# A change to a kernel

A Trainium2 kernel in raw Bass. Each change is traced through the code before it is run; then its result is given, and at the end why.

## The inputs

From the reference program:

~~~python
D_MODEL = 1024
BATCH = 1
SEQ = 256
DEPTH = 1
HEAD_DIM = 64
HEADS_PER_GROUP = 8
ATTN_GROUPS = ((128, 1), (512, 4), (2048, 16))
N_GROUPS = len(ATTN_GROUPS)
N_ATTN_HEADS = N_GROUPS * HEADS_PER_GROUP
ATTN_WIDTH = HEADS_PER_GROUP * HEAD_DIM
QKV_WIDTH = N_GROUPS * 3 * ATTN_WIDTH
BLOCK = 128
POOL_WINDOWS = (2, 4, 8, 16)
POOL_GROUPS = len(POOL_WINDOWS)
POOL_WIDTH = D_MODEL // 2
PGW = POOL_WIDTH // POOL_GROUPS
NUM_BUCKETS = 32
MAX_DISTANCE = 2048
EPS = 1e-6
SPLIT_SIZES = (QKV_WIDTH, ATTN_WIDTH, POOL_WIDTH, POOL_WIDTH, D_MODEL, D_MODEL)
SPLIT_POINTS = (QKV_WIDTH,
                QKV_WIDTH + ATTN_WIDTH,
                QKV_WIDTH + ATTN_WIDTH + POOL_WIDTH,
                QKV_WIDTH + ATTN_WIDTH + 2 * POOL_WIDTH,
                QKV_WIDTH + ATTN_WIDTH + 2 * POOL_WIDTH + D_MODEL)
IN_WIDTH = QKV_WIDTH + ATTN_WIDTH + 2 * POOL_WIDTH + 2 * D_MODEL
DEPTH_2 = 2
GRID_W = 64
CTX_LEN = 256
MIX_HALF = D_MODEL // 2
RET_HEADS = 4
def setup_inputs(seed=0):
    out = dict(first_inputs(seed))
    for name, value in second_inputs(seed + 1).items():
        if name != "x":
            out[name + "_2"] = value
    return out
def setup_inputs(seed=0):
    import zlib
    import numpy as np
    out = dict(_drawn_inputs(seed))
    spreads = {}
    factors = {'norm_g': 3.026,
     'b_ada': 8.0,
     'ev_gla_gk_b_2': 8.0,
     'ev_gla_norm_g_2': 28.425,
     'od_sink_2': 35.451}
    for name, (base, spread) in spreads.items():
        noise = np.random.default_rng([zlib.crc32(name.encode()), seed]).standard_normal(out[name].shape)
        drawn = base * np.exp(spread * noise) if base else spread * noise
        out[name] = __import__('jax').numpy.asarray(drawn.astype(out[name].dtype))
    for name, factor in factors.items():
        out[name] = (out[name] * factor).astype(out[name].dtype)
    return out
~~~

## The kernel

This version passes the check below. Parts that the changes do not touch are left out, as marked.

~~~python
import math
from contextlib import ExitStack
import numpy as np
import concourse.bass as bass
from concourse import mybir
P = 128
D = 1024
KT = D // P
S = 256
NT = S // P
HEADS, HD, GROUPS = 8, 64, 3
DILS = (1, 4, 16)
# ... lines 13 to 15 left out
RH, DK, DV = 4, 64, 128
RANK, TAU = 16, 16.0
CH = 64
QH, KVH, AHD = 16, 4, 64
# ... lines 20 to 22 left out
UC = 256
W_IN, EV_IN = 8192, 3104
RAW, SPL, LEAD, GSP, GSA, GSB = 2, 4, 3, 8, 3, 2
# ... lines 26 to 55 left out
    half = AHD // 2
# ... lines 57 to 91 left out
def build(nc, a, out, cst, at, keep, scratch):
# ... lines 93 to 95 left out
    with ctx:
        sems = {}
        def sem(name):
            if name not in sems:
                sems[name] = ctx.enter_context(nc.semaphore(name))
            return sems[name]
        def sb(name, shape, dt=f32, where=ctx):
            return where.enter_context(nc.sbuf_tensor(name, shape, dt))
        def flat(t):
            return t[tuple([slice(None)] * len(t.shape))] if len(t.shape) == 2 else \
                t.rearrange({3: "p a b -> p (a b)", 4: "p a b c -> p (a b c)"}[len(t.shape)])
# ... lines 107 to 112 left out
        mod = sb("mod", [P, 24 + 4 * 48])
        aff = sb("aff", [P, 8, KT])
# ... lines 115 to 120 left out
        whi = [sb(f"whi{i}", [P, KT * UC], f32r) for i in range(SPL)]
        wlo = [sb(f"wlo{i}", [P, KT * UC], f32r) for i in range(SPL)]
        bank = [ctx.enter_context(nc.psum_tensor(f"bank{i}", [P, 512], f32)) for i in range(8)]
        def const(name, rows=P):
            o, n = at[name]
            return C[0:rows, o:o + n]
        ident, anti = const("ident"), const("anti")
        xres = sb("xres", [P, NT, D])
        A = ExitStack()
        graw_a = [sb(f"graw_a{i}", [P, 2, 512], where=A) for i in range(GSA)]
        sb("shift_h", [P, 16], where=A)
        h_hi, h_lo = [sb(n, [P, KT, S], f32r, A) for n in ("h_hi", "h_lo")]
        mz_hi, mz_lo = [sb(n, [P, 4, S], f32r, A) for n in ("mz_hi", "mz_lo")]
        sb("shift_za", [P, 16], where=A)
        za = sb("za", [P, NT, 512], where=A)
# ... lines 136 to 138 left out
        trA = [flat(t) for t in probT]
# ... lines 140 to 147 left out
            line = sb("line", [HEADS, GROUPS, 384], where=e)
        with ExitStack() as e:
# ... lines 150 to 157 stand in the diff
        with ExitStack() as e:
            qT = sb("qT", [P, GROUPS, 4, S], where=e)
# ... lines 160 to 169 stand in the diff
        graw_both = sb("graw_b", [P, GSB, 2, 512], where=B)
        graw_b = [graw_both[:, i] for i in range(GSB)]
        lrow = graw_both.rearrange("p i a b -> p i (a b)")
        sb("shift_a", [P, 16], where=B)
        a_hi, a_lo = [sb(n, [P, KT, T], f32r, B) for n in ("a_hi", "a_lo")]
        sb("shift_tr", [P, 16], where=B)
        trB = [sb(f"trB{i}", [P, T], where=B) for i in range(2)]
# ... lines 177 to 188 stand in the diff
                la = sb("la", [P, 4, 512], where=e2)
            kv = sb("kv", [P, 8, DV], where=e)
            sp = sb("sp", [P, 8, DV], where=e)
            dec = sb("dec", [P, 4, 8], where=e)
# ... lines 193 to 198 stand in the diff
            Y = sb("Y", [P, 4, D], where=e)
            bns = sb("bns", [P, 4, 4, 6], where=e)
            bna = sb("bna", [P, 4, 8], where=e)
            with ExitStack() as e2:
                cres = sb("cres", [P, 2, D], where=e2)
                sb("shift_m", [P, 16], where=e2)
                m_hi, m_lo = [sb(n, [P, KT, T], f32r, e2) for n in ("m_hi", "m_lo")]
# ... lines 206 to 224 left out
        trh = [trB[i // 2][:, (i % 2) * S:(i % 2 + 1) * S] for i in range(4)]
# ... lines 226 to 232 left out
        def add(w, c0, cols, banks, kt=KT, k0=0):
            units.append((block(w, k0, kt, c0, cols), kt, cols, banks))
        w_in = a["w_in"][0]
        ATT = GROUPS * 3 * 512
        for c0 in (ATT + 512, ATT + 768, ATT + 1024, ATT + 1280):
            add(w_in, c0, UC, 1)
        for c0 in range(0, ATT + 512, UC):
# ... lines 240 to 246 stand in the diff
            add(a["w_out"][0], c0, UC, 1)
# ... lines 248 to 254 stand in the diff
        for c0 in range(0, D, UC):
            add(a["ev_w_out_2"][0], c0, UC, 2)
        U_M0 = len(units)
# ... lines 258 to 266 left out
        for c0 in range(0, D, UC):
            add(qkv, c0, UC, 1)
        U_OD = len(units)
        for c0 in range(0, D, UC):
# ... lines 271 to 277 left out
        before = [0]
# ... lines 279 to 281 left out
        place = {}
        def in_halves(u0, n):
            for j in range(n):
                for s in range(2):
# ... lines 286 to 291 stand in the diff
        in_halves(U_QKV, 2)
        vblocks = [(a["w_ada"][0], 4 * n, n, [(0, 4 * n)]) for n in range(6)]
        M0, M0C, M1, M1C = 24, 72, 120, 168
# ... lines 295 to 301 left out
        steps = [(qt, h) for qt in range(NT) for h in range(HEADS)]
# ... lines 303 to 313 stand in the diff
        RES = [0, 9, 13, 18, 22]
        be = before[U_EVO]
        ROW_BANKS = {2: (6, 7, (be + 2) % 4, (be + 3) % 4), 3: (4, 5, 6, 7), 4: (2, 3), 5: (4, 5)}
        TILES = 4
        def at_(v, r, per):
            return v if r is None else v + r * per
        def taken(eng, b):
            eng.wait_ge(free[b % 4], b // 4 + 1)
        def normalised(eng, call, i):
            eng.wait_ge(ln_odd if i % 2 else ln_even, call + 1)
        def all_taken(eng, b):
            for i in range(min(4, b)):
                taken(eng, b - 1 - i)
# ... lines 327 to 330 left out
        gemv_done, gemv_row, aff_done = sem("gemv_done"), sem("gemv_row"), sem("aff_done")
        hi_done, lo_done, tile_done = sem("hi_done"), sem("lo_done"), sem("tile_done")
        free = [sem(f"bank_free{i}") for i in range(4)]
        vsum, red_done, mod_done = sem("vsum"), sem("red_done"), sem("mod_done")
        filled = sem("filled")
        tr_full, tr_tmp, tr_hi, tr_lo = sem("tr_full"), sem("tr_tmp"), sem("tr_hi"), sem("tr_lo")
        vchain = sem("vector_chain")
        vec_t, vec_c, cvec_done = sem("vec_t"), sem("vec_c"), sem("cvec_done")
        line_mm, line_done, line_out, strip_full = sem("line_mm"), sem("line_done"), sem("line_out"), [sem("strip_full0"), sem("strip_full1")]
        sq_sum, root, x_scaled = sem("sq_sum"), sem("root"), sem("x_scaled")
        mz_part = sem("mz_part")
# ... lines 342 to 347 stand in the diff
        z_mm, la_done, lg_done = sem("z_mm"), sem("la_done"), sem("lg_done")
        bc_mm, ex_done, qk_done, kt_mm, kir_done, kv_mm, kv_done, s_mm, sc_done, sp_done, o_mm, ss_done, gy_done = \
            [sem(n) for n in ("bc_mm", "ex_done", "qk_done", "kt_mm", "kir_done", "kv_mm", "kv_done", "s_mm",
                              "sc_done", "sp_done", "o_mm", "ss_done", "gy_done")]
        achain, y_scaled = sem("act_chain"), sem("y_scaled")
        ln_var, ln_root, ln_inv, ln_even, ln_odd = [sem(n) for n in ("ln_var", "ln_root", "ln_inv", "ln_even", "ln_odd")]
        sq_done, hid_hi, hid_lo = sem("sq_done"), sem("hid_hi"), sem("hid_lo")
# ... lines 355 to 378 left out
        def _(sp_):
# ... lines 380 to 388 left out
            for q in range(PRE_Q):
                load_quarter(sp_, q)
                if q == 1:
                    sp_.dma_start(xres[:, :, :], a["x"][0].rearrange("(m p) n -> p m n", p=P)).then_inc(load_x, 16)
# ... lines 393 to 403 stand in the diff
                sp_.dma_start(gkw[d * RANK:(d + 1) * RANK, cs], a["ev_gla_gk_w_2"][0, d]).then_inc(load_gk, 16)
                sp_.dma_start(gkw[2 * RANK:2 * RANK + 1, cs], a["ev_gla_gk_b_2"][0, d:d + 1]).then_inc(load_gk, 16)
# ... lines 406 to 412 stand in the diff
            def ln_rows(l, s):
# ... lines 414 to 420 stand in the diff
            for u in range(U_EVO + LEAD + 1, U_M0):
# ... lines 422 to 451 left out
        def _(pool):
# ... lines 453 to 480 left out
            pool.wait_ge(at_s, len(steps))
# ... lines 482 to 488 stand in the diff
                load_q(q)
# ... lines 490 to 523 left out
        def _(pe):
# ... lines 525 to 555 left out
            def col_half(u, c0, hi, lo, b, part=(0, 1), t0=None):
                wh, wl = [w[u % SPL][:, :].rearrange("p (k n) -> p k n", k=KT) for w in (whi, wlo)]
                pe.wait_ge(lo_done, u + 1)
                pe.wait_ge(free[b % 4], b // 4)
                for n in part:
                    o = bank[b % 4][:, n * S:(n + 1) * S]
                    for k in range(KT):
                        if t0 is not None and n == 0:
                            pe.wait_ge(tr_lo, t0 + k + 1)
                        for i, (w, x) in enumerate(((wh, hi), (wl, hi), (wh, lo))):
                            mm = nc.tensor.matmul(o, w[:, k, n * P:(n + 1) * P], x[:, k, c0:c0 + S],
                                                  start=(k == 0 and i == 0), stop=(k == KT - 1 and i == 2))
                if 1 in part:
                    mm.then_inc(tile_done, 1)
            def row_half(u, s, hi, lo, part=(0, 1), ready=None):
                b = place[u, s]
                wh, wl = [w[u % SPL][:, :].rearrange("p (k n) -> p k n", k=KT) for w in (whi, wlo)]
                pe.wait_ge(lo_done, u + 1)
                pe.wait_ge(free[b % 4], b // 4)
                for n in part:
# ... lines 576 to 595 stand in the diff
                    gemv_turn(21)
                row_half(u0 + 1, 1, hi, lo)
                pe.wait_ge(mod_done, blocks)
# ... lines 599 to 668 left out
            def gemv_turn(n, b=6):
                pe.wait_ge(gemv_row, n + 1)
                vecs = vblocks[n][3]
                v0, nv, c0 = vecs[0][0], len(vecs), 256 + 4 * n if n < 4 else 0
                if n >= 4:
                    pe.wait_ge(mod_done, n)
                for s_ in range(2):
                    mm = nc.tensor.matmul(bank[b][:, c0 + s_:c0 + s_ + 4 * nv - 1:2],
                                          acc[:, (n % 2) * 256 + s_ * P:(n % 2) * 256 + (s_ + 1) * P],
                                          const("sel")[:, 2 * v0:2 * v0 + 2 * nv], start=True, stop=True)
                mm.then_inc(red_done, 1)
            gq = [PRE_Q]
            def quarters(n):
                for _ in range(n):
                    gemv(gq[0])
                    gq[0] += 1
# ... lines 685 to 792 left out
            for n, (qt, h) in enumerate(steps):
# ... lines 794 to 801 left out
                if qt:
                    prob_transposes(n, 1)
                    if more:
                        logits(n + 1, (2,))
# ... lines 806 to 832 stand in the diff
                for i in range(TILES):
# ... lines 834 to 876 left out
            def heads(first):
                head_sums(first)
                for hd in range(first, first + RH):
# ... lines 880 to 917 stand in the diff
            for u in range(U_EVO + 1, U_M0):
# ... lines 919 to 973 left out
            pe.wait_ge(rowb_done, 3)
            loop_reduce(2, lambda v, per: v)
            mlp(*M0_ARGS, range(3, 8), 0, hid=HID_FIRST)
# ... lines 977 to 983 stand in the diff
            row_half(U_LAST + 3, 0, m_hi, m_lo)
# ... lines 985 to 993 left out
                mm.then_inc(kq_t, 1)
# ... lines 995 to 1005 stand in the diff
                    row_unit(u, a_hi, a_lo, range(NT, TILES), before[u])
# ... lines 1007 to 1068 left out
        def _(act):
            def split_hi(u):
                if u >= len(units):
                    return
                _, kt, cols, _b = units[u]
                act.wait_ge(raw_full[u % RAW], 16 * (u // RAW + 1))
                if u >= SPL:
                    act.wait_ge(tile_done, freed[u - SPL])
                nc.scalar.activation(whi[u % SPL][:, 0:kt * cols], raw[u % RAW][:, 0:kt * cols], ACT.Copy).then_inc(hi_done, 1)
            def transposed_hi(t0, kts, T, hi, tmp):
                for kt in range(kts):
                    t = t0 + kt
                    act.wait_ge(tr_tmp, t + 1)
                    nc.scalar.activation(hi[:, kt, 0:T], tmp[t % 2][:, 0:T], ACT.Copy).then_inc(tr_hi, 1)
            def take(b):
                act.wait_ge(tile_done, b + 1)
                return bank[b % 4]
# ... lines 1086 to 1104 left out
            def gemv_take(n):
                act.wait_ge(gemv_done, 4 * n + 4)
                if n >= 2:
                    act.wait_ge(red_done, n - 1)
                nc.scalar.activation(acc[:, (n % 2) * 256:(n % 2 + 1) * 256], bank[1 + 6 * (n % 2) if n < 4 else 7][:, 0:256],
                                     ACT.Copy).then_inc(gemv_row, 1)
# ... lines 1111 to 1162 left out
            for n, (qt, h) in enumerate(steps):
# ... lines 1164 to 1172 left out
                    gate_unit(n // 2 - 1)
                if n % 2 == 0:
# ... lines 1175 to 1187 stand in the diff
            i.then_inc(sq_sum, 1)
            act.wait_ge(sq_sum, 3)
            nc.scalar.activation(stat[:, 2:4], stat[:, 0:2], ACT.Sqrt, bias=stat[:, 40:41], scale=1.0 / D).then_inc(root, 1)
            link = Count()
# ... lines 1192 to 1224 stand in the diff
                                act.wait_ge(o_mm, RH)
                            src = take(b + n)
                            for hh in range(2):
                                for half in range(2):
                                    last = nc.scalar.activation(qd[64 * half:64 * half + 64, 2 * n + hh, :],
                                                                src[64 * hh:64 * hh + 64, :], ACT.Copy,
                                                                scale=1.0 if group else DK ** -0.5)
# ... lines 1232 to 1265 left out
            def head_out(hd):
# ... lines 1267 to 1273 left out
                                                accum_out=ssq[:, 0, i, col:col + 1])
# ... lines 1275 to 1280 stand in the diff
                    if hd < 4 * g + 4:
# ... lines 1282 to 1285 left out
                cs = slice(4 - 4 * g, 8 - 4 * g)
# ... lines 1287 to 1293 stand in the diff
            gemv_take(21)
            def norm_part(call, y0, r0):
                act.wait_ge(ln_var, call + 1)
                nc.scalar.activation(bna[:, y0:y0 + 2, 2], bna[:, y0:y0 + 2, 1], ACT.Sqrt, bias=stat[:, 41:42]).then_inc(ln_root, 1)
                act.wait_ge(ln_inv, call + 1)
# ... lines 1299 to 1318 stand in the diff
                split_hi(nxt + 1)
# ... lines 1320 to 1454 left out
        def _(dve):
            chain = Count()
            def link(ins):
                ins.then_inc(vchain, 1)
                chain.up()
                dve.wait_ge(vchain, chain.at())
            def split_lo(u):
                if u >= len(units):
                    return
                _, kt, cols, _b = units[u]
                s, n = u % SPL, kt * cols
                dve.wait_ge(hi_done, u + 1)
                if u >= SPL:
                    dve.wait_ge(tile_done, freed[u - SPL])
                nc.vector.tensor_tensor(wlo[s][:, 0:n], raw[u % RAW][:, 0:n], bf(whi[s], n), ALU.subtract).then_inc(lo_done, 1)
            def take(b):
                dve.wait_ge(tile_done, b + 1)
                return bank[b % 4]
            def take_mod(n, b=6):
                dve.wait_ge(red_done, n + 1)
                b0 = vblocks[n][1]
                for i, (_cv, col) in enumerate(vblocks[n][3]):
                    last = nc.vector.tensor_tensor(mod[:, col:col + 4], bank[b][:, 4 * i:4 * i + 4], biasT[:, b0:b0 + 4], ALU.add)
                last.then_inc(mod_done, 1)
# ... lines 1479 to 1566 left out
            for n, (qt, h) in enumerate(steps):
# ... lines 1568 to 1581 left out
                nc.vector.scalar_tensor_tensor(out=z, in0=bank[7][:, 384:384 + HD], scalar=stat[:, 15:16], in1=z,
                                               op0=ALU.mult, op1=ALU.mult).then_inc(at_z, 1)
# ... lines 1584 to 1608 stand in the diff
                cs = slice(j * UC, (j + 1) * UC)
                v = take(b)[:, :].rearrange("p (m n) -> p m n", m=2)
                ins = nc.vector.tensor_tensor(tmpa[:, :, cs], v, spread(grow_a[:, cs], [[0, 2], [1, UC]]), ALU.mult)
# ... lines 1612 to 1636 stand in the diff
                        for n in range(2):
                            if group:
                                dve.wait_ge(o_mm, RH)
                            src = take(b + n)
                            for hh in range(2):
                                for half in range(2):
                                    last = nc.vector.tensor_scalar(ki[64 * half:64 * half + 64, 2 * n + hh, :],
                                                                   src[64 * hh:64 * hh + 64, :],
                                                                   DK ** -0.5 if group else 1.0, None, ALU.mult)
# ... lines 1646 to 1653 stand in the diff
                for t, e in ((qd, ex[0]), (ki, ex[1])):
# ... lines 1655 to 1705 left out
            for g in range(2):
# ... lines 1707 to 1710 left out
                for hd in range(4 * g, 4 * g + 4):
                    head_states(hd)
# ... lines 1713 to 1720 stand in the diff
                link(nc.vector.reciprocal(ssq[:, 2, :, cs], ssq[:, 1, :, cs]))
# ... lines 1722 to 1728 stand in the diff
                                        spread(g[:, cs], [[0, 2], [1, UC]]), ALU.mult).then_inc(free[b % 4], 1)
                dve.wait_ge(free[b % 4], at)
                if alpha is None:
                    nc.vector.tensor_tensor(dst[:, :, cs], dst[:, :, cs], tmp, ALU.add).then_inc(vchain, 1)
# ... lines 1733 to 1754 left out
            def affine(call, k, sh, sc):
                rows = LN_AFF[call]
# ... lines 1757 to 1759 left out
                link(nc.vector.scalar_tensor_tensor(out=aff[:, rows + 1, :], in0=mod[:, sc:sc + 8], scalar=1.0,
# ... lines 1761 to 1771 stand in the diff
                split_lo(nxt)
# ... lines 1773 to 2025 left out
~~~

## The check

Each version is built for the chip and then run in the instruction-level simulator with its race detector on. The run must end, and the outputs must be finite and agree with the reference within bounds. A version can fail by a data race, a semaphore race, a deadlock, NaN or inf, wrong values, a read of memory that it has not written, or a refusal by the build. The simulator fills memory that was never written with NaN and refuses most reads of bytes that still belong to an earlier tile.

## Change 1, to the kernel above

~~~diff
--- before.py
+++ after.py
@@ -150,8 +150,9 @@
             u_row = sb("u_row", [P, NT, 512], where=e)
             zpT = sb("zpT", [P, 4, S], where=e)
             poolM = sb("poolM", [P, 4, NT, S], where=e)
-        gaT = sb("gaT", [P, KT, S], where=A)
-        gpT = sb("gpT", [P, KT, S], where=A)
+        with ExitStack() as e:
+            gaT, gpT = [sb(n, [P, KT, S], where=e) for n in ("gaT", "gpT")]
+        mg_hi, mg_lo = [sb(n, [P, KT, S], f32r, A) for n in ("mg_hi", "mg_lo")]
         with ExitStack() as e:
             sb("beside_line", [P, 384], where=e)
             pre = [sb(f"pre{i}", [P, 2, 512], where=e) for i in range(GSP)]
@@ -160,10 +161,13 @@
             kT = sb("kT", [P, GROUPS, 4, S], where=e)
             vR = sb("vR", [P, GROUPS, NT, 512], where=e)
         with ExitStack() as e:
-            at_hi, at_lo = [sb(n, [P, 4, S], f32r, e) for n in ("at_hi", "at_lo")]
+            with ExitStack() as e2:
+                at_hi, at_lo = [sb(n, [P, 4, S], f32r, e2) for n in ("at_hi", "at_lo")]
+            crow = sb("crow", [P, 2, D], where=e)
             grow_a = sb("grow_a", [P, D], where=e)
             frow = sb("frow", [P, D], where=e)
             tmpa = sb("tmpa", [P, NT, D], where=e)
+        mg_sum = flat(tmpa)
         A.close()
         T = 2 * S
         B = ExitStack()
@@ -177,12 +181,7 @@
         with ExitStack() as e:
             gy = sb("gy", [P, 4, D], where=e)
             vv = sb("vv", [P, 4, 512], where=e)
-            with ExitStack() as e2:
-                crow = sb("crow", [P, 2, D], where=e2)
             qd = sb("qd", [P, 4, T], where=e)
-            with ExitStack() as e2:
-                lrT = sb("lrT", [2 * RANK + 1, T], where=e2)
-                gkw = sb("gkw", [2 * RANK + 1, 2 * RH * DK], where=e2)
             ki = sb("ki", [P, 4, T], where=e)
             kir = sb("kir", [P, 4, P], where=e)
             with ExitStack() as e2:
@@ -193,6 +192,9 @@
             lgam = sb("lgam", [P, 12], where=e)
             ssq = sb("ssq", [P, 3, 4, 8], where=e)
             ex = [sb(f"ex{i}", [P, T], where=e) for i in range(2)]
+            with ExitStack() as e2:
+                lrT = sb("lrT", [2 * RANK + 1, T], where=e2)
+                gkw = sb("gkw", [2 * RANK + 1, 2 * RH * DK], where=e2)
             sc = [sb(f"sc{i}", [P, 4, P], where=e) for i in range(2)]
             sc2 = sb("sc2", [P, 4, P], where=e)
         with ExitStack() as e:
@@ -240,7 +242,7 @@
             add(w_in, c0, UC, 1)
         for c0 in range(ATT + 1536, W_IN, UC):
             add(w_in, c0, UC, 1)
-        for w in ("w_attn_br", "w_pool_br"):
+        for w in ("w_pool_br", "w_attn_br"):
             for c0 in (0, 512):
                 add(a[w][0], c0, 512, 2, kt=4)
         for c0 in range(0, D, UC):
@@ -248,7 +250,7 @@
         U_GATES, U_BR = 24, 32
         U_EV = len(units)
         ev = a["ev_w_in_2"][0]
-        add(ev, EV_IN - 2 * RANK, 2 * RANK, 1)
+        add(ev, EV_IN - 2 * RANK, 2 * RANK, 2)
         for c0 in (1536, 1792, 2048, 2304, 2560, 2816, 0, 256, 512, 768, 1024, 1280):
             add(ev, c0, UC, 2)
         U_EVO = len(units)
@@ -286,6 +288,8 @@
                     place[u0 + j, s] = before[u0] + n * s + j
                 freed[u0 + j] = before[u0] + n + j + 1
         U_LAST = U_M0 + 28
+        place[36, 0] = before[36]
+        in_halves(U_EV, 4)
         in_halves(U_EVO, 4)
         in_halves(U_M0, 3)
         in_halves(U_LAST, 4)
@@ -303,11 +307,12 @@
         def rounds(n):
             return n if n < HEADS else HEADS + 2 * (n - HEADS)
         FILLS = 6
-        UNIT_Q = dict(zip(range(U_EV, U_M0), [0] + 2 * [1, 1, 1, 1, 0, 0] + [2, 2, 2, 2]))
+        UNIT_Q = dict(zip(range(U_EV, U_M0), [0] + 2 * [0, 0, 1, 1, 1, 1] + [2, 2, 2, 2]))
         U_Q = 88
         LOOP_Q = [[0, 1], [2, 3], [], [4, 5], [6, 7], [], [], []]
         LN_CALL = [0, 2, 4, 5]
-        LN_T0 = [28, 36, 44, 52, 60]
+        LN_T0 = [32, 40, 48, 56, 64]
+        EV_T0, EVO_T0 = (8, 16), 24
         LN_AFF = [0, 2, 4, 6, 0]
         HID_FIRST = [4, 4, 5, 5, 6, 6, 7, 8]
         res_mul = sem("res_mul")
@@ -342,6 +347,7 @@
         pool_mm, pool_ev, mz_tmp = sem("pool_mm"), sem("pool_ev"), sem("mz_tmp")
         at_s, at_mx, at_p, at_t, at_pt, at_pv, at_z = [sem(n) for n in ("at_s", "at_mx", "at_p", "at_t", "at_pt", "at_pv", "at_z")]
         merged, merged_hi, merged_lo = sem("merged"), sem("merged_hi"), sem("merged_lo")
+        za_t, at_high, at_low = sem("za_t"), sem("at_high"), sem("at_low")
         rowb, rowb_done = sem("rowb"), sem("rowb_done")
         x_new = sem("x_new")
         load_ctx, load_gk, load_th, load_ln, load_cr = [sem(n) for n in ("load_ctx", "load_gk", "load_th", "load_ln", "load_cr")]
@@ -393,11 +399,8 @@
                 if q in (10, 15):
                     load({10: 0, 15: 1}[q])
             load(2)
-            for u in range(LEAD, U_EV + LEAD):
+            for u in range(LEAD, 39):
                 load(u)
-            sp_.wait_ge(merged_lo, 1)
-            sp_.dma_start(crow[:, :, :], a["ctx_2"][0].rearrange("(m p) n -> p m n", p=P)).then_inc(load_ctx, 16)
-            sp_.wait_ge(x_new, 6)
             sp_.wait_ge(filled, FILLS + 1)
             for d in range(2):
                 cs = slice(d * RH * DK, (d + 1) * RH * DK)
@@ -406,7 +409,7 @@
                 th = a["ev_ret_theta_2"]
                 sp_.dma_start(lgam[64 * d:64 * d + 64, 0:4],
                               bass.AP(tensor=th.tensor, offset=th.offset + 4 * d, ap=[[0, 64], [1, 4]])).then_inc(load_th, 16)
-            for u in range(U_EV + LEAD, U_EVO):
+            for u in range(39, U_EVO):
                 load(u)
             for u in range(U_EVO, U_EVO + LEAD + 1):
                 load(u)
@@ -414,7 +417,7 @@
                 for i, v in enumerate((a["ln_g_2"], a["ln_b_2"])):
                     sp_.dma_start(lrow[:, i, :], bass.AP(tensor=v.tensor, offset=v.offset + (2 * l + s) * D,
                                                          ap=[[0, P], [1, D]])).then_inc(load_ln, 16)
-            sp_.wait_ge(tr_full, 28)
+            sp_.wait_ge(tr_full, EVO_T0 + KT)
             sp_.dma_start(cres[:, :, :], a["ctx_2"][0].rearrange("(m p) n -> p m n", p=P)).then_inc(load_cr, 16)
             sp_.wait_ge(gemv_done, U_Q)
             ln_rows(0, 0)
@@ -482,7 +485,6 @@
             pool.wait_ge(at_pv, rounds(len(steps)))
             fg = a["final_g"]
             pool.dma_start(frow[:, :], bass.AP(tensor=fg.tensor, offset=fg.offset, ap=[[0, P], [1, D]])).then_inc(load_f, 16)
-            pool.wait_ge(x_new, 6)
             pool.memset(gkw[:, :], 0.0).then_inc(filled, 1)
             pool.memset(lrT[:, :], 1.0).then_inc(filled, 1)
             for q in range(Q_B, U_Q):
@@ -576,20 +578,22 @@
                     o, ms = bank[b % 4][:, n * UC:(n + 1) * UC], slice((2 * s + n) * P, (2 * s + n + 1) * P)
                     for k in range(KT):
                         if ready is not None and n == 0:
-                            pe.wait_ge(ready[0], ready[1] + k + 1)
+                            pe.wait_ge(ready[0], ready[1](k))
                         for j, (w, x) in enumerate(((wh, hi), (wh, lo), (wl, hi))):
                             mm = nc.tensor.matmul(o, x[:, k, ms], w[:, k, :],
                                                   start=(k == 0 and j == 0), stop=(k == KT - 1 and j == 2))
                 if 1 in part:
                     mm.then_inc(tile_done, 1)
+            def turn_rows(rows):
+                for k in range(KT):
+                    for n in range(NT):
+                        mm = nc.tensor.transpose(bank[4 + k // 2][:, (k % 2) * S + n * P:(k % 2) * S + (n + 1) * P],
+                                                 rows[:, n, k * P:(k + 1) * P], ident)
+                    mm.then_inc(tr_full, 1)
             def turn_half(call, tiles):
                 for i in tiles:
                     normalised(pe, call, i)
-                for k in range(KT):
-                    for n, i in enumerate(tiles):
-                        mm = nc.tensor.transpose(bank[4 + k // 2][:, (k % 2) * S + n * P:(k % 2) * S + (n + 1) * P],
-                                                 Y[:, i, k * P:(k + 1) * P], ident)
-                    mm.then_inc(tr_full, 1)
+                turn_rows(Y[:, tiles[0]:tiles[0] + 2, :])
             def second_half(u0, call, hi, lo, blocks):
                 row_half(u0, 1, hi, lo)
                 if call == 0:
@@ -806,27 +810,63 @@
                     values(n, 1)
                 u = U_GATES + n // 2
                 col_unit(u, h_hi, h_lo, S, before[u], (n % 2, n % 2 + 1))
+            pe.wait_ge(mz_part, 2)
+            col_unit(32, mz_hi, mz_lo, S, before[32])
             pe.wait_ge(at_z, len(steps))
-            transposed_unit(8, S, lambda i, k: za[:, i, k * P:(k + 1) * P], U_BR, at_hi, at_lo, None, before[U_BR], True)
-            col_unit(U_BR + 1, at_hi, at_lo, S, before[U_BR + 1])
-            pe.wait_ge(mz_part, 2)
-            for u in (34, 35):
-                col_unit(u, mz_hi, mz_lo, S, before[u])
+            for k in range(4):
+                for i in range(NT):
+                    mm = nc.tensor.transpose(bank[4 + k // 2][:, (k % 2) * S + i * P:(k % 2) * S + (i + 1) * P],
+                                             za[:, i, k * P:(k + 1) * P], ident)
+                if k % 2:
+                    mm.then_inc(za_t, 1)
+            col_unit(33, mz_hi, mz_lo, S, before[33])
+            pe.wait_ge(at_low, 2)
+            col_unit(34, at_hi, at_lo, S, before[34])
             broadcast_row(lambda k: mod[:, 16 + k:17 + k], 4)
-            pe.wait_ge(merged_lo, 1)
-            for u in range(36, 40):
-                row_unit(u, h_hi, h_lo, range(NT), before[u])
+            col_unit(35, at_hi, at_lo, S, before[35])
+            row_half(36, 0, mg_hi, mg_lo, ready=(merged_lo, lambda k: k // 2 + 1))
+            row_unit(37, mg_hi, mg_lo, range(NT), before[37])
+            pe.wait_ge(load_ctx, 16)
+            pe.wait_ge(rowb_done, 1)
+            turn_rows(crow)
+            for u in (38, 39):
+                row_unit(u, mg_hi, mg_lo, range(NT), before[u])
+            def low_rank(s):
+                b = place[U_EV, s]
+                wh, wl = [w[U_EV % SPL][:, 0:KT * 2 * RANK].rearrange("p (k n) -> p k n", k=KT) for w in (whi, wlo)]
+                pe.wait_ge(lo_done, U_EV + 1)
+                pe.wait_ge(free[b % 4], b // 4)
+                for k in range(KT):
+                    pe.wait_ge(tr_lo, EV_T0[s] + k + 1)
+                    xs = slice(s * S, (s + 1) * S)
+                    for i, (w, x) in enumerate(((wh, a_hi), (wl, a_hi), (wh, a_lo))):
+                        mm = nc.tensor.matmul(bank[b % 4][0:2 * RANK, 0:S], w[:, k, :], x[:, k, xs],
+                                              start=(k == 0 and i == 0), stop=(k == KT - 1 and i == 2))
+                mm.then_inc(tile_done, 1)
+            def ev_half(j, s, part=(0, 1)):
+                u = U_EV + j
+                if j < 3:
+                    col_half(u, s * S, a_hi, a_lo, place[u, s], part)
+                else:
+                    row_half(u, s, a_hi, a_lo, part)
+            low_rank(0)
+            ev_half(1, 0)
+            ev_half(2, 0, (0,))
             pe.wait_ge(x_new, 6)
-            pe.wait_ge(load_ctx, 16)
-            transposed_unit(12, T, lambda i, k: crow[:, i, k * P:(k + 1) * P] if i < 2 else xres[:, i - 2, k * P:(k + 1) * P],
-                            U_EV, a_hi, a_lo, None, before[U_EV], True)
-            taken(pe, before[U_EV])
+            turn_rows(xres)
+            ev_half(2, 0, (1,))
+            ev_half(3, 0)
+            low_rank(1)
+            ev_half(1, 1)
+            taken(pe, place[U_EV, 0])
+            taken(pe, place[U_EV, 1])
             pe.wait_ge(load_gk, 64)
             for i in range(TILES):
-                if i >= 2:
-                    pe.wait_ge(la_done, i - 1)
-                nc.tensor.matmul(bank[4 + i % 2][:, :], lrT[:, i * P:(i + 1) * P], gkw[:, :], start=True, stop=True)\
-                    .then_inc(z_mm, 1)
+                nc.tensor.matmul(bank[4 + i][:, :], lrT[:, i * P:(i + 1) * P], gkw[:, :], start=True, stop=True).then_inc(z_mm, 1)
+            ev_half(2, 1)
+            ev_half(3, 1)
+            pe.wait_ge(la_done, 4)
+            quarters(UNIT_Q[U_EV + 3])
             def decay_sums(h):
                 if h:
                     pe.wait_ge(ex_done, 2 * h)
@@ -880,38 +920,35 @@
                     if hd + 1 < first + RH:
                         head_sums(hd + 1)
                     n = 11 + hd + hd // RH
-                    if hd > first:
-                        gemv_turn(n - 1, 3)
+                    gemv_turn(n - 1, 3)
                     quarters(2)
                     head_out(hd)
                     quarters(2)
             def mixer_units(u0, group):
-                for u in range(u0, u0 + 6):
+                for u in range(u0 if group else u0 + 3, u0 + 6):
                     if u - u0 < 2:
                         col_unit(u, a_hi, a_lo, T, before[u])
                     else:
                         row_unit(u, a_hi, a_lo, range(TILES), before[u])
                     if u - u0 == 0 and group:
                         gemv_turn(14)
-                    if u - u0 == 4:
-                        gemv_turn(15 if group else 10)
                     quarters(UNIT_Q[u])
             mixer_units(U_EV + 1, 0)
             all_taken(pe, before[U_EV + 7])
-            pe.wait_ge(mod_done, 11)
             for h in range(RH):
                 decay_sums(h)
             heads(0)
+            pe.wait_ge(mod_done, 14)
             mixer_units(U_EV + 7, 1)
             all_taken(pe, before[U_EV + 13])
-            pe.wait_ge(mod_done, 16)
+            pe.wait_ge(mod_done, 15)
             heads(RH)
             pe.wait_ge(gy_done, 2 * RH)
             pe.wait_ge(mod_done, 19)
             pe.wait_ge(gemv_row, 20)
             gate_rows((M0C + 16, M0 + 16), ROW_BANKS[2])
             pe.wait_ge(y_scaled, 2)
-            transposed_unit(20, T, lambda i, k: gy[:, i, k * P:(k + 1) * P], U_EVO, a_hi, a_lo, range(2), place[U_EVO, 0])
+            transposed_unit(EVO_T0, T, lambda i, k: gy[:, i, k * P:(k + 1) * P], U_EVO, a_hi, a_lo, range(2), place[U_EVO, 0])
             pe.wait_ge(rowb_done, 2)
             gemv_turn(19)
             quarters(UNIT_Q[U_EVO])
@@ -977,7 +1014,7 @@
             with pe.Fori(0, 2) as r:
                 mlp(*M0_ARGS, range(8), 1, reg=r)
             mlp(*M0_ARGS, range(4), 3)
-            row_half(U_LAST, 0, m_hi, m_lo, ready=(hid_lo, 24))
+            row_half(U_LAST, 0, m_hi, m_lo, ready=(hid_lo, lambda k: 24 + k + 1))
             row_half(U_LAST + 1, 0, m_hi, m_lo)
             loop_reduce(5, lambda v, per: v + 3 * per)
             row_half(U_LAST + 2, 0, m_hi, m_lo)
@@ -995,11 +1032,11 @@
             for u in range(U_QKV, U_OD):
                 j = u - U_QKV - 2
                 if j == -2:
-                    row_half(u, 0, a_hi, a_lo, ready=(tr_lo, LN_T0[2]))
+                    row_half(u, 0, a_hi, a_lo, ready=(tr_lo, lambda k: LN_T0[2] + k + 1))
                     row_half(u + 1, 0, a_hi, a_lo, part=(0,))
                     turn_half(3, (2, 3))
                     row_half(u + 1, 0, a_hi, a_lo, part=(1,))
-                    row_half(u, 1, a_hi, a_lo, ready=(tr_lo, LN_T0[3]))
+                    row_half(u, 1, a_hi, a_lo, ready=(tr_lo, lambda k: LN_T0[3] + k + 1))
                 elif j == -1:
                     row_half(u, 1, a_hi, a_lo)
                 else:
@@ -1175,13 +1212,39 @@
                     split_hi(U_GATES + n // 2 + LEAD)
             gate_unit(7)
             act.wait_ge(load_k, 16)
-            transposed_hi(8, 4, S, at_hi, trA)
-            for u in range(32, 36):
-                split_hi(u + LEAD)
-            act.wait_ge(merged, 1)
-            nc.scalar.activation(flat(h_hi), flat(gaT), ACT.Copy).then_inc(merged_hi, 1)
-            for u in range(36, 40):
-                split_hi(u + LEAD)
+            split_hi(35)
+            for i in range(2):
+                act.wait_ge(za_t, i + 1)
+                nc.scalar.activation(flat(at_hi)[:, 512 * i:512 * i + 512], bank[4 + i][:, :], ACT.Copy).then_inc(at_high, 1)
+            split_hi(36)
+            split_hi(37)
+            for i in range(4):
+                act.wait_ge(merged, i + 1)
+                fs = slice(512 * i, 512 * i + 512)
+                nc.scalar.activation(flat(mg_hi)[:, fs], mg_sum[:, fs], ACT.Copy).then_inc(merged_hi, 1)
+                if i == 1:
+                    split_hi(38)
+            act.wait_ge(tile_done, before[36])
+            act.dma_start(crow[:, :, :], a["ctx_2"][0].rearrange("(m p) n -> p m n", p=P)).then_inc(load_ctx, 16)
+            def affine_rows(t0, c0, scale, shift):
+                def high(k):
+                    act.wait_ge(tr_tmp, t0 + k + 1)
+                    nc.scalar.activation(a_hi[:, k, c0:c0 + S], trh[k % 4], ACT.Copy).then_inc(tr_hi, 1)
+                for k in range(KT):
+                    act.wait_ge(tr_full, t0 + (k | 1) + 1)
+                    if k >= 4:
+                        act.wait_ge(tr_lo, t0 + k - 3)
+                    nc.scalar.activation(trh[k % 4], bank[4 + k // 2][:, (k % 2) * S:(k % 2 + 1) * S], ACT.Identity,
+                                         bias=shift(k), scale=scale(k)).then_inc(tr_tmp, 1)
+                    if k:
+                        high(k - 1)
+                high(KT - 1)
+            split_hi(39)
+            split_hi(40)
+            split_hi(41)
+            act.wait_ge(aff_done, 2)
+            affine_rows(EV_T0[0], 0, lambda k: aff[:, 1, k:k + 1], lambda k: mod[:, M0C + k:M0C + k + 1])
+            split_hi(42)
             act.wait_ge(x_new, 4)
             for m in range(NT):
                 i = nc.scalar.activation(tmpa[:, m, :], xres[:, m, :], ACT.Square, accum_out=stat[:, m:m + 1])
@@ -1192,33 +1255,54 @@
             def step(ins):
                 ins.then_inc(achain, 1)
                 act.wait_ge(achain, link.up())
-            transposed_hi(12, KT, T, a_hi, trB)
             split_hi(U_EV + LEAD)
-            b = before[U_EV]
             act.wait_ge(filled, FILLS + 2)
-            nc.scalar.activation(lrT[0:2 * RANK, :], take(b)[0:2 * RANK, :], ACT.Copy).then_inc(free[b % 4], 1)
+            def low_rank(s):
+                b = place[U_EV, s]
+                nc.scalar.activation(lrT[0:2 * RANK, s * S:(s + 1) * S], take(b)[0:2 * RANK, 0:S], ACT.Copy).then_inc(free[b % 4], 1)
+            def queries(s):
+                b = place[U_EV + 1, s]
+                src = take(b)[:, :].rearrange("p (n t) -> p n t", n=2)
+                for hh in range(2):
+                    for half in range(2):
+                        last = nc.scalar.activation(qd[64 * half:64 * half + 64, hh:4:2, s * S:(s + 1) * S],
+                                                    src[64 * hh:64 * hh + 64, :, :], ACT.Copy, scale=DK ** -0.5)
+                last.then_inc(free[b % 4], 1)
+            def first_values(s):
+                b = place[U_EV + 3, s]
+                nc.scalar.activation(vv[:, 2 * s:2 * s + 2, 0:UC], take(b)[:, :].rearrange("p (m n) -> p m n", m=2),
+                                     ACT.Copy).then_inc(free[b % 4], 1)
+            low_rank(0)
+            queries(0)
+            affine_rows(EV_T0[1], S, lambda k: aff[:, 2, k:k + 1], lambda k: mod[:, M0 + k:M0 + k + 1])
+            first_values(0)
+            low_rank(1)
+            split_hi(U_EV + 1 + LEAD)
+            queries(1)
             for i in range(TILES):
                 act.wait_ge(z_mm, i + 1)
-                if i:
-                    act.wait_ge(la_done, i)
-                step(nc.scalar.activation(ex[0][:, :], bank[4 + i % 2][:, :], ACT.Abs))
-                step(nc.scalar.activation(ex[0][:, :], ex[0][:, :], ACT.Exp, scale=-1.0))
-                nc.scalar.activation(ex[1][:, :], ex[0][:, :], ACT.Ln, bias=1.0).then_inc(lg_done, 1)
+                last = nc.scalar.activation(la[:, i, :], bank[4 + i][:, :], ACT.Abs)
+            step(last)
+            for i in range(TILES):
+                last = nc.scalar.activation(la[:, i, :], la[:, i, :], ACT.Exp, scale=-1.0)
             act.wait_ge(load_th, 32)
             step(nc.scalar.activation(lgam[:, 4:8], lgam[:, 0:4], ACT.Exp))
+            for i in range(TILES):
+                nc.scalar.activation(la[:, i, :], la[:, i, :], ACT.Ln, bias=1.0).then_inc(lg_done, 1)
             step(nc.scalar.activation(lgam[:, 4:8], lgam[:, 4:8], ACT.Ln, bias=1.0, scale=-1.0))
             step(nc.scalar.activation(lgam[:, 8:12], lgam[:, 4:8], ACT.Copy, scale=-1.0))
+            split_hi(U_EV + 2 + LEAD)
+            first_values(1)
+            split_hi(U_EV + 3 + LEAD)
             def take_rows(n):
                 act.wait_ge(rowb, n)
                 for i, b in enumerate(ROW_BANKS[n]):
                     last = nc.scalar.activation(grow[n][:, i // 2, 512 * (i % 2):512 * (i % 2) + 512], bank[b][:, :], ACT.Copy)
                 last.then_inc(rowb_done, 1)
             def mixer_units(u0, group):
-                for u in range(u0, u0 + 6):
+                for u in range(u0 if group else u0 + 3, u0 + 6):
                     split_hi(u + LEAD)
                     b, j = before[u], u - u0
-                    if j == 4:
-                        gemv_take(15 if group else 10)
                     if j == 0:
                         for n in range(2):
                             if group:
@@ -1275,6 +1359,7 @@
                 last.then_inc(ss_done, 1)
             for g in range(2):
                 mixer_units(U_EV + 1 + 6 * g, g)
+                gemv_take(10 + 5 * g)
                 for hd in range(4 * g, 4 * g + 4):
                     decays(hd)
                 for hd in range(4 * g, 4 * g + 5):
@@ -1287,7 +1372,7 @@
                 act.wait_ge(ss_done, 4 * g + 4)
                 nc.scalar.activation(ssq[:, 1, :, cs], ssq[:, 0, :, cs], ACT.Sqrt, bias=stat[:, 40:41], scale=1.0 / DV)\
                     .then_inc(root, 1)
-            transposed_hi(20, KT, T, a_hi, trB)
+            transposed_hi(EVO_T0, KT, T, a_hi, trB)
             split_hi(U_EVO + LEAD)
             take_rows(2)
             gemv_take(20)
@@ -1299,20 +1384,9 @@
                 nc.scalar.activation(Y[:, y0 + 1, :], R[r0 + 1], ACT.Identity, bias=bna[:, y0 + 1, 4:5],
                                      scale=bna[:, y0 + 1, 3:4]).then_inc(ln_odd, 1)
             def affine_half(call, c0):
-                t0, g = LN_T0[call], LN_AFF[call]
-                act.wait_ge(aff_done, 2 + LN_CALL.index(call - call % 2))
-                def high(k):
-                    act.wait_ge(tr_tmp, t0 + k + 1)
-                    nc.scalar.activation(a_hi[:, k, c0:c0 + S], trh[k % 4], ACT.Copy).then_inc(tr_hi, 1)
-                for k in range(KT):
-                    act.wait_ge(tr_full, t0 + (k | 1) + 1)
-                    if k >= 4:
-                        act.wait_ge(tr_lo, t0 + k - 3)
-                    nc.scalar.activation(trh[k % 4], bank[4 + k // 2][:, (k % 2) * S:(k % 2 + 1) * S], ACT.Identity,
-                                         bias=aff[:, g + 1, k:k + 1], scale=aff[:, g, k:k + 1]).then_inc(tr_tmp, 1)
-                    if k:
-                        high(k - 1)
-                high(KT - 1)
+                g = LN_AFF[call]
+                act.wait_ge(aff_done, 3 + LN_CALL.index(call - call % 2))
+                affine_rows(LN_T0[call], c0, lambda k: aff[:, g, k:k + 1], lambda k: aff[:, g + 1, k:k + 1])
             def second_half(call, nxt):
                 norm_part(call, 0, 0)
                 split_hi(nxt)
@@ -1584,25 +1658,50 @@
                 if n % 2 == 0:
                     split_lo(U_GATES + n // 2 + LEAD)
             dve.wait_ge(load_k, 16)
-            transposed(8, 4, S, at_hi, at_lo, trA, lambda k: [(0, S, None, None)])
-            for u in range(32, 36):
-                split_lo(u + LEAD)
-                t = gaT if u < 34 else gpT
+            def branch(u, t):
                 for i in range(2):
                     b = before[u] + i
-                    j = 4 * (u % 2) + 2 * i
-                    part = t[:, j:j + 2, :]
-                    nc.vector.tensor_tensor(part, take(b)[:, :].rearrange("p (m n) -> p m n", m=2), part, ALU.mult)\
-                        .then_inc(free[b % 4], 1)
-            all_taken(dve, before[36])
-            nc.vector.tensor_tensor(flat(gaT), flat(gaT), flat(gpT), ALU.add).then_inc(merged, 1)
-            dve.wait_ge(merged_hi, 1)
-            nc.vector.tensor_tensor(flat(h_lo), flat(gaT), flat(h_hi).bitcast(f32), ALU.subtract).then_inc(merged_lo, 1)
+                    part = flat(t)[:, (2 * (u % 2) + i) * 512:(2 * (u % 2) + i + 1) * 512]
+                    nc.vector.tensor_tensor(part, take(b)[:, :], part, ALU.mult).then_inc(free[b % 4], 1)
+            def low_merged(i):
+                dve.wait_ge(merged_hi, i + 1)
+                fs = slice(512 * i, 512 * i + 512)
+                nc.vector.tensor_tensor(flat(mg_lo)[:, fs], mg_sum[:, fs], flat(mg_hi)[:, fs].bitcast(f32), ALU.subtract)\
+                    .then_inc(merged_lo, 1)
+            split_lo(35)
+            branch(32, gpT)
+            for i in range(2):
+                dve.wait_ge(at_high, i + 1)
+                fs = slice(512 * i, 512 * i + 512)
+                nc.vector.tensor_tensor(flat(at_lo)[:, fs], bank[4 + i][:, :], flat(at_hi)[:, fs].bitcast(f32), ALU.subtract)\
+                    .then_inc(at_low, 1)
+            nc.vector.tensor_scalar(aff[:, 1, :], mod[:, M0C + 8:M0C + 16], 1.0, None, ALU.add)
+            nc.vector.tensor_scalar(aff[:, 2, :], mod[:, M0 + 8:M0 + 16], 1.0, None, ALU.add).then_inc(aff_done, 1)
+            branch(33, gpT)
+            split_lo(36)
+            split_lo(37)
+            for i in range(4):
+                u, b = 34 + i // 2, before[34] + i
+                fs = slice(512 * i, 512 * i + 512)
+                if i == 2:
+                    split_lo(38)
+                nc.vector.tensor_tensor(flat(gaT)[:, fs], take(b)[:, :], flat(gaT)[:, fs], ALU.mult).then_inc(free[b % 4], 1)
+                taken(dve, b)
+                nc.vector.tensor_tensor(mg_sum[:, fs], flat(gaT)[:, fs], flat(gpT)[:, fs], ALU.add).then_inc(merged, 1)
+                if i % 2:
+                    low_merged(i - 1)
+                    low_merged(i)
             dve.wait_ge(rowb, 1)
             for i in range(2):
                 last = nc.vector.tensor_copy(grow_a[:, 512 * i:512 * i + 512], bank[4 + i][:, :])
             last.then_inc(rowb_done, 1)
             dve.wait_ge(rowb_done, 1)
+            dve.wait_ge(merged_lo, 4)
+            def low_rows(t0, c0):
+                for k in range(KT):
+                    dve.wait_ge(tr_hi, t0 + k + 1)
+                    nc.vector.tensor_tensor(a_lo[:, k, c0:c0 + S], trh[k % 4], a_hi[:, k, c0:c0 + S].bitcast(f32),
+                                            ALU.subtract).then_inc(tr_lo, 1)
             for u in range(36, 40):
                 split_lo(u + LEAD)
                 b, j = before[u], u - 36
@@ -1612,25 +1711,35 @@
                 ins.then_inc(free[b % 4], 1)
                 taken(dve, b)
                 nc.vector.tensor_tensor(xres[:, :, cs], xres[:, :, cs], tmpa[:, :, cs], ALU.add).then_inc(x_new, 1)
+                if u == 38:
+                    low_rows(EV_T0[0], 0)
             dve.wait_ge(root, 2)
             link(nc.vector.reciprocal(stat[:, 4:6], stat[:, 2:4]))
             dve.wait_ge(load_f, 48)
             for m in range(NT):
                 nc.vector.scalar_tensor_tensor(out=xres[:, m, :], in0=xres[:, m, :], scalar=stat[:, 4 + m:5 + m],
                                                in1=frow[:, :], op0=ALU.mult, op1=ALU.mult).then_inc(x_new, 1)
-            nc.vector.tensor_scalar(aff[:, 1, :], mod[:, M0C + 8:M0C + 16], 1.0, None, ALU.add)
-            link(nc.vector.tensor_scalar(aff[:, 2, :], mod[:, M0 + 8:M0 + 16], 1.0, None, ALU.add))
-            transposed(12, KT, T, a_hi, a_lo, trB,
-                       lambda k: [(0, S, aff[:, 1, k:k + 1], mod[:, M0C + k:M0C + k + 1]),
-                                  (S, T, aff[:, 2, k:k + 1], mod[:, M0 + k:M0 + k + 1])])
+            def keys(s):
+                b = place[U_EV + 2, s]
+                src = take(b)[:, :].rearrange("p (n t) -> p n t", n=2)
+                for hh in range(2):
+                    for half in range(2):
+                        last = nc.vector.tensor_copy(ki[64 * half:64 * half + 64, hh:4:2, s * S:(s + 1) * S],
+                                                     src[64 * hh:64 * hh + 64, :, :])
+                last.then_inc(free[b % 4], 1)
             split_lo(U_EV + LEAD)
+            low_rows(EV_T0[1], S)
+            keys(0)
+            split_lo(U_EV + 1 + LEAD)
             for i in range(TILES):
-                dve.wait_ge(z_mm, i + 1)
                 dve.wait_ge(lg_done, i + 1)
-                nc.vector.scalar_tensor_tensor(out=la[:, i, :], in0=bank[4 + i % 2][:, :], scalar=0.0, in1=ex[1][:, :],
+                nc.vector.scalar_tensor_tensor(out=la[:, i, :], in0=bank[4 + i][:, :], scalar=0.0, in1=la[:, i, :],
                                                op0=ALU.min, op1=ALU.subtract).then_inc(la_done, 1)
+            split_lo(U_EV + 2 + LEAD)
+            keys(1)
+            split_lo(U_EV + 3 + LEAD)
             def mixer_units(u0, group):
-                for u in range(u0, u0 + 6):
+                for u in range(u0 if group else u0 + 3, u0 + 6):
                     split_lo(u + LEAD)
                     b = before[u]
                     if u - u0 == 1:
@@ -1646,8 +1755,6 @@
                             last.then_inc(free[(b + n) % 4], 1)
                     if u - u0 == 1 and group:
                         take_mod(14)
-                    if u - u0 == 5:
-                        take_mod(15 if group else 10)
             def decays(hd):
                 gla, h = hd < RH, hd % RH
                 dve.wait_ge(ex_done, 2 * (hd + 1))
@@ -1713,8 +1820,7 @@
                     if hd < 4 * g + 3:
                         head_scores(hd + 1)
                     head_gate(hd)
-                    if hd > 4 * g:
-                        take_mod(10 + hd + g, 3)
+                    take_mod(10 + hd + g, 3)
                 cs = slice(4 - 4 * g, 8 - 4 * g)
                 dve.wait_ge(root, 3 + g)
                 dve.wait_ge(gy_done, 4 * g + 4)
@@ -1722,7 +1828,7 @@
                 g4 = gy[:, :, 512 - 512 * g:1024 - 512 * g].rearrange("p i (h n) -> p i h n", h=4)
                 nc.vector.tensor_tensor(g4, g4, spread(ssq[:, 2, :, cs], [[8, 4], [1, 4], [0, DV]]), ALU.mult).then_inc(y_scaled, 1)
             gg = vecT[:, ROWS["gla_g"]:ROWS["gla_g"] + 1]
-            transposed(20, KT, T, a_hi, a_lo, trB, lambda k: [(0, T, gg if k >= 4 else None, None)])
+            transposed(EVO_T0, KT, T, a_hi, a_lo, trB, lambda k: [(0, T, gg if k >= 4 else None, None)])
             def add_gated(b, at, g, dst, cs, tmp, alpha=None):
                 tmp = tmp[:, :].rearrange("p (m n) -> p m n", m=2)
                 nc.vector.tensor_tensor(tmp, bank[b % 4][:, :].rearrange("p (m n) -> p m n", m=2),
@@ -1761,11 +1867,7 @@
                                                     in1=vecT[:, b0:b0 + 8], op0=ALU.add, op1=ALU.mult))
                 return nc.vector.tensor_tensor(aff[:, rows + 1, :], aff[:, rows + 1, :], mod[:, sh:sh + 8], ALU.add)
             def low_half(call, c0):
-                t0 = LN_T0[call]
-                for k in range(KT):
-                    dve.wait_ge(tr_hi, t0 + k + 1)
-                    nc.vector.tensor_tensor(a_lo[:, k, c0:c0 + S], trh[k % 4], a_hi[:, k, c0:c0 + S].bitcast(f32),
-                                            ALU.subtract).then_inc(tr_lo, 1)
+                low_rows(LN_T0[call], c0)
             def second_half(call, u0, nxt, gated):
                 finish_norm(call, 0, 0)
                 gated(0)
~~~

### Trace

1. The diff in order, without judgement:
   - SBUF: gaT/gpT become temporary and mg_hi/mg_lo take their bytes. crow moves onto at_hi/at_lo. mg_sum aliases tmpa. lrT/gkw move from ki onto sc.
   - Units: the two branch weights swap. Unit 40 gets two banks. `place`/`freed` gain entries for 36 and 40..43. UNIT_Q and the T0 constants change.
   - Semaphores: za_t, at_high and at_low are new.
   - SP: the gk/theta loads come before unit 39 and lose `x_new`. The crow load goes to ACT.
   - Pool: `x_new, 6` leaves the memsets.
   - PE: `ready` becomes a function. turn_rows, halved units 40..43, four z banks and gemv_turn at every head are new.
   - ACT and DVE: chunked at/mg splits, affine_rows, halved evacuations and moved gemv_take/take_mod.

2. Does the stack layout let the early writes land on live bytes? Byte offsets from A: za ends at 12288+64+16384+8192+64+4096 = 41088. Let X be the three unprinted lines after it. Then mg_hi is at 41088+X, mg_lo at 49280+X, crow/at at 57472+X, grow_a at 65664+X, frow at 69760+X, and tmpa covers 73856+X to 82048+X. In B, trB ends at 45184, gy at 61568, vv at 69760, qd at 77952, ki at 86144, kir at 88192 and la at 96384. lgam starts at 96512, ex ends at 101056, and lrT/gkw end at 105152.

3. X is left out, but the version that passes bounds it. There crow lay at 69760..77952 and was loaded after `merged_lo`, beside live grow_a. That needs X >= 12288. At 12288 the new crow lands exactly on the old one, mg_lo on vv and frow on ki's second half.

4. Do the Pool memsets and SP's theta load, now without `x_new`, hit tmpa? At X = 12288 tmpa ends at 94336, below lgam at 96512 and lrT at 101056. They do cover vR, at this X 94336..106624. Pool keeps `pool.wait_ge(at_pv, rounds(len(steps)))`, and SP keeps `filled, FILLS + 1`, which follows it. An overlap would need X above 14464; no printed line shows that.

5. mg aliases. Sum i follows `taken(dve, b)` with b = before[34]+i. The gpT chunk was freed on the same semaphore four tiles earlier, so the wait covers both. ACT writes mg_hi chunk i after `merged` i+1, when gaT chunk i is dead. low_merged(0) and (1) come after sums 0 and 1 and wait for `merged_hi`. PE waits for `k // 2 + 1`: 1 at k=0, 2 at k=3, 4 at k=7. DVE rewrites tmpa only after `merged_lo, 4`.

6. Branch algebra: units 32 and 33 now carry w_pool_br, read mz and multiply gpT; 34 and 35 carry w_attn_br, read at and multiply gaT. Chunks 2*(u%2)+i run 0..3. The operands match.

7. crow: ACT waits for `tile_done, before[36]`, after the last at_hi/at_lo matmul. PE waits for `load_ctx, 16`. Later qd overwrites it only after unit 41's half 0, behind the transposes on PE.

8. Banks 4..7. za fills 4 and 5, ACT reads, and DVE reads after at_high. PE waits for `at_low, 2` before the row broadcast, and for rowb_done before turn_rows(crow). turn_rows(xres) follows low_rank(0), which waited for tr_lo 16, so ACT has read the first set. The z products follow low_rank(1), at tr_lo 24. Bank 7's gemv quarter follows `la_done, 4`. ACT's Abs and DVE's min read one bank, ordered by lg_done.

9. trh reuse: affine_rows for half 1 writes trh[0..3] with no tr_lo wait for k<4. Could low_rows of half 0 still read them? ACT waited for `x_new, 4`, which unit 39 gives after low_rows(EV_T0[0], 0) on DVE, whose queue is strict FIFO according to the Trainium skill's PSUM page. PE's turn for half 1 also follows tr_lo 16, and ACT waits for tr_full 18 before the first write. That orders it a second way.

10. Counts. The za transposes leave the tr counters, so 12 becomes 8; two half calls give 8..15 and 16..23, then 24, then 32 and up. SP waits for 32. aff_done gains one, and affine_half moves from 2+ to 3+. Tiles with B=before[40]: PE produces B..B+3, B+4, B+5, then B+6, B+7, as `place` says. freed[40]=B+5, freed[41]=B+6, freed[42]=B+7, freed[43]=B+8.

11. Deadlock, by hand. DVE split_lo(38) at i=2 needs ACT's split at i==1, which needs only sums 0 and 1. ACT affine half 0 at k=4 needs DVE low_rows after unit 38's tile, and PE makes that tile after turning crow. PE stops between parts of ev_half(2,0) for `x_new, 6`; DVE needs root 2, and ACT gives it after x_new 4. ACT's split_hi(44) needs tile B+4, before which PE needs the free from low_rank(0) and tr_lo 24, both earlier on ACT and DVE. z_mm needs B+4 freed, done by ACT low_rank(1). ev_half(2,1) needs keys(0), and ev_half(3,1) needs first_values(0); both precede the la work. Splits run 35..46 with none skipped, and mixer_units resumes at u=44 with 47.

12. Indices: `hh:4:2` gives hh and hh+2, the old 2*n+hh. Queries keep DK**-0.5 and keys keep 1. Low rank fills lrT rows 0..31 and row 32 stays 1.0. The la steps compute min(z,0) - ln(1+exp(-|z|)), the Abs and Exp stages separated by `step` and the Ln stage by `lg_done` before they are read.

13. gemv: UNIT_Q gives unit 43 one quarter and 44..46 three, which completes block 10. Turn 10 waits for gemv_row 11; turns 10..13 run in heads(0), giving mod_done 14. Block 15 is likewise complete before heads(4), and turns 15..18 reach 19. The first head's turn now uses bank 3. all_taken frees the unit tiles, but what decay_sums keeps in bank 3 is left out; the other heads already turned there.

14. Weighing: no printed line shows a fault. The riskiest new access is the early write of lgam/lrT/gkw beside live tmpa. `pool.wait_ge(at_pv, rounds(len(steps)))` orders it against vR, and the inferred layout keeps it off tmpa. The unprinted X, hidden aff_done waits and bank 3 remain as residual risks. The forecast is a pass.

Verdict before the run: it passes the check (chance of passing: 77 in 100).

### Result

The version passed the check. It also gave the right result on a Trainium2 chip.

## Why change 1 passed

A near version failed with a data race:

~~~text
PsumBankConflict: PSUM bank conflict (core 0): PE WRITE(bank3) and the earlier DVE READ(bank3) both use PSUM bank 3, partitions 0-31, and nothing orders them: the earlier instruction is DVE instruction #387 and engine PE is only synchronized with DVE instructions through #384.
Prior Instruction I-12563 : DVE TensorTensor out=[dt.float32@mod_set+100:[[216, 128], [1, 4]]] in=[dt.float32@bank3_set+4:[[512, 128], [1, 4]], dt.float32@biasT_set+52:[[120, 128], [1, 4]]] op=AluOpType.add  update:S[mod_done]++1
[cut]
~~~

From that version to this one:

~~~diff
--- before.py
+++ after.py
@@ -939,4 +939,5 @@
                 decay_sums(h)
             heads(0)
+            pe.wait_ge(mod_done, 14)
             mixer_units(U_EV + 7, 1)
             all_taken(pe, before[U_EV + 13])
~~~

The weak point is PSUM bank 3 after `heads(0)`. The head at hd=3 runs `gemv_turn(13, 3)`, and DVE's `take_mod(13, 3)` reads bank 3 after `head_gate`, then raises `mod_done` to 14.

That read has no `free` increment, so `col_unit`'s wait on `free` does not cover it. In the near version PE enters `mixer_units(U_EV + 7, 1)` at once. The added `pe.wait_ge(mod_done, 14)` orders the two.

The message fits: the DVE add reads `biasT_set+52`, which is 4·13, and `bank3_set+4`, and updates `mod_done`. PE knew DVE only through #384, not #387. The PE write is not identified; likely it is unit 47's second tile.

Counting the units gives `before[40]` = 44 (the line that fills `before` is left out). Unit 40 now has two banks, so unit 47 starts at tile 44+2+12 = 58 and uses banks 2 and 3. In the old kernel it started at 57 and used banks 1 and 2, and `gemv_turn(14)` made PE wait for `mod_done` 14 before unit 48 reached bank 3.

The message states the rule as enforced here. The Trainium skill's PSUM page says that two engines must not access one bank and quadrant at the same time.

The trace in hindsight. The forecast was right. Step 13 came nearest: "Turns 10..13 run in heads(0), giving mod_done 14", but it never asked who waits for 14 before unit 47 writes bank 3, nor recounted the banks after unit 40 gained one. Its bank 3 doubt looked at the start of `heads(0)`, not the end, and step 14 named an SBUF overlap as the riskiest access. Steps 3 and 4 rest on X, the size of left-out lines, which step 3 inferred from the layout of the version that passed. The pass, in the simulator and in the chip run, goes with the doubts on X, the hidden `aff_done` waits and the first head's bank 3 turn; it shows no failure from them but does not print their lines.

To carry over. When a unit's tile count changes in a rotation over PSUM banks, recompute which banks every later unit uses. For any bank also used outside the rotation, find the wait that orders its last outside read before the next unit's write.
